# A change to a kernel

A Trainium2 kernel in Tile. Each change is traced through the code before it is run; then its result is given, and at the end why.

## The inputs

From the reference program:

~~~python
D_MODEL = 2048
BATCH = 1
SEQ = 256
DEPTH = 1
N_META = 16
HEAD_DIM = 64
ATTN_WIDTH = D_MODEL // 2
N_HEADS = ATTN_WIDTH // HEAD_DIM
N_KV_HEADS = N_HEADS // 4
KV_GROUP = N_HEADS // N_KV_HEADS
KV_WIDTH = N_KV_HEADS * HEAD_DIM
SSM_WIDTH = D_MODEL - ATTN_WIDTH
SSM_GROUP_CH = 16
SSM_GROUPS = SSM_WIDTH // SSM_GROUP_CH
SSM_STATE = 64
WINDOW = 128
BLOCK = 128
PAD = BLOCK - N_META
D_FF = 4 * D_MODEL
IN_WIDTH = ATTN_WIDTH + 2 * KV_WIDTH + SSM_WIDTH
NORM_EPS = 1e-6
NEG_INF = -1e30
STEP_MIN = 1e-3
STEP_MAX = 1e-1
_first_inputs = first_inputs
_narrow_inputs = first_inputs
GRID_W = 64
CTX_LEN = 256
BRANCH_WIDTH = 1024
N_BRANCH = 3
HY_WIDTH = BRANCH_WIDTH
HY_ORDER = 2
HY_CONV = 3
HY_EMB = 33
HY_BANDS = (HY_EMB - 1) // 2
HY_FILTER_HIDDEN = 64
HY_DECAY_TARGET = 1e-2
HY_FAST_DECAY = 0.3
HY_SLOW_DECAY = 1.5
HG_HEADS = 8
HG_DK = 128
HG_DV = BRANCH_WIDTH // HG_HEADS
HG_FWIDTH = HG_HEADS * HG_DK
HG_WIDTH = HG_HEADS * HG_DV
HG_F_MIN = 1e-30
DN_QK_HEADS = 4
def setup_inputs(seed=0):
    out = dict(first_inputs(seed))
    for name, value in second_inputs(seed + 1).items():
        if name != "x":
            out[name + "_2"] = value
    return out
def setup_inputs(seed=0):
    import zlib
    import numpy as np
    out = dict(_drawn_inputs(seed))
    spreads = {}
    factors = {'ssm_lambda_re': 200.0,
     'c_ctx_2': 2.767,
     'ssm_lambda_im': 28.672,
     'ssm_log_step': 29.92,
     'ssm_b_re': 38.952,
     'ssm_b_im': 39.184,
     'ssm_c_re': 39.288,
     'ssm_c_im': 38.672}
    for name, (base, spread) in spreads.items():
        noise = np.random.default_rng([zlib.crc32(name.encode()), seed]).standard_normal(out[name].shape)
        drawn = base * np.exp(spread * noise) if base else spread * noise
        out[name] = __import__('jax').numpy.asarray(drawn.astype(out[name].dtype))
    for name, factor in factors.items():
        out[name] = (out[name] * factor).astype(out[name].dtype)
    return out
~~~

## The kernel

This version passes the check below. Parts that the changes do not touch are left out, as marked.

~~~python
import math
from contextlib import ExitStack, contextmanager
import numpy as np
import concourse.bass as bass
import concourse.tile as tile
from concourse import mybir
F32 = mybir.dt.float32
F32R = mybir.dt.float32r
I32 = mybir.dt.int32
AF = mybir.ActivationFunctionType
ALU = mybir.AluOpType
AX = mybir.AxisListType
PSUM = bass.MemoryType.PSUM
D = 2048
NT = 256
L1 = 272
RATES = (0.2, 0.3, 0.5, 0.5)
RATE_C = 0.26
MAGIC = 12582912.0
TWO_PI_IN = 6.283185
# ... lines 21 to 27 left out
class Vecs:
    def __init__(self):
        self.parts, self.at, self.n = [], {}, 0
    def add(self, name, a):
        a = np.asarray(a, np.float32)
        if a.shape[0] < 128:
            a = np.concatenate([a, np.zeros((128 - a.shape[0], a.shape[1]), np.float32)], 0)
        self.at[name] = (self.n, self.n + a.shape[1])
        self.parts.append(a)
        self.n += a.shape[1]
def layout(inp):
# ... lines 39 to 41 left out
    rep = lambda row: np.broadcast_to(row.reshape(1, -1), (128, row.size))
# ... lines 43 to 62 left out
    vec.add("sinks", rep(f["attn_sinks"][0]))
    st = lambda a: a.reshape(32, 128).T
    vec.add("lre", st(f["ssm_lambda_re"][0]))
    vec.add("lim", st(f["ssm_lambda_im"][0]))
    vec.add("lst", st(np.repeat(f["ssm_log_step"][0][:, None], 64, 1)))
    bc = {}
    for nm in ("re", "im"):
        b = f["ssm_b_" + nm][0].reshape(32, 2, 64, 16)
        bb = np.zeros((2, 64, 32, 2, 16), np.float32)
        c = f["ssm_c_" + nm][0].reshape(32, 2, 16, 64)
        cc = np.zeros((2, 64, 32, 2, 16), np.float32)
# ... lines 74 to 76 left out
        bc[nm] = (bb.reshape(128, 8, 128), cc.reshape(128, 8, 128))
    out["ssm_bc"] = np.stack([bc["re"][0], bc["im"][0], bc["re"][1], bc["im"][1]], 2).transpose(1, 0, 2, 3)
    w2 = f["w_in_2"][0]
    for nm_, lo, hi in (("ff", 0, 1024), ("fb", 1024, 2048), ("dk", 3072, 3584), ("dv", 3584, 4608),
                        ("hq", 4640, 5664), ("hg", 5664, 6688), ("dq", 6688, 7200), ("dz", 7200, 8224),
                        ("hy", 8224, 11296)):
        out["w2_" + nm_] = pack(w2[:, lo:hi], 8, 256)
# ... lines 84 to 93 left out
    cc = np.zeros((128, 16, 32), np.float32)
# ... lines 95 to 100 left out
    out["hy_w3"] = np.concatenate([f["hy_filt_w3_2"][0], np.zeros((64, 4096), np.float32)], 0)
    fw = np.zeros((128, 128), np.float32)
# ... lines 103 to 109 left out
    for j in range(3):
        vec.add(f"hcw{j}", cols(f["hy_conv_w_2"][0][j]))
    vec.add("hcb", cols(f["hy_conv_b_2"][0]))
    for nm_ in "qkv":
        for j in range(3):
            vec.add(f"dc{nm_}{j}", cols(f[f"dn_conv_{nm_}_2"][0][j]))
    vec.add("hgw", f["hg_norm_w_2"][0][:, None])
    vec.add("dnw", f["dn_norm_w_2"][0][:, None])
    vec.add("alog", np.concatenate([f["dn_a_log_2"][0].reshape(16), np.zeros(16, np.float32)])[:, None])
    vec.add("dtb", np.concatenate([f["dn_dt_bias_2"][0].reshape(16), np.zeros(16, np.float32)])[:, None])
    vec.add("lbl", np.concatenate([cols(f["hg_lb_logits_2"][d, 0]) for d in range(2)], 1))
    out["vecs"] = np.concatenate(vec.parts, 1)
# ... lines 122 to 137 stand in the diff
    cst.add("onecol", oc)
    i_ = np.arange(128)
    up = (i_[:, None] <= i_[None, :]).astype(np.float32)
    late.add("triu", up)
    late.add("tril", up.T)
    late.add("triu1", up - np.eye(128))
    late.add("tril1", up.T - np.eye(128))
    bm = np.zeros((128, 4, 32))
    for b in range(4):
        bm[32 * b:32 * b + 32, b] = 1
    late.add("blockmask", bm.reshape(128, 128))
    s_, t_ = np.arange(32)[:, None], np.arange(32)[None, :]
    lev = [((s_ // (2 * h)) == (t_ // (2 * h))) & ((s_ // h) % 2 == 0) & ((t_ // h) % 2 == 1) for h in (16, 8, 4, 2, 1)]
    for nm_, tr in (("mcf", False), ("mcb", True)):
        m = np.stack([(l.T if tr else l) for l in lev] + [s_ == t_], 1).astype(np.float32)
        late.add(nm_, np.tile(m.reshape(32, 192), (4, 1)))
    seg = np.zeros((2, 128, 7, 128), np.float32)
    j_ = i_[:, None]
    for li, h in enumerate((64, 32, 16, 8, 4, 2, 1)):
# ... lines 157 to 162 left out
    m_, ff_ = np.arange(128)[:, None], np.arange(128)[None, :]
    ang = [2 * np.pi * ((2 * m_ + e) * (2 * ff_ + 1) % 1024) / 1024 for e in range(2)]
    fwd = [g(a) for a in ang for g in (np.cos, np.sin)]
    out["dft"] = np.stack(fwd + [a.T * (2.0 / 512) for a in fwd], 1)
    L = 256
    t1 = np.linspace(0.0, 1.0, L, dtype=np.float32)[:, None]
    a1 = np.float32(2.0 * math.pi / L) * np.arange(L, dtype=np.float32)[:, None]
    bands = np.linspace(1e-4, 15, 16, dtype=np.float32)[None, :]
    feats = np.concatenate([t1, np.cos(bands * a1), -np.sin(bands * a1)], -1)
    late.add("feats", feats.T)
    deltas = np.abs(np.linspace(math.log(1e-2) / 1.5, math.log(1e-2) / 0.3, 1024, dtype=np.float32))
    out["window"] = np.exp(-t1 * deltas[None, :]).reshape(128, 2, 1024)
    out["cst"] = np.concatenate(cst.parts, 1)
    out["late"] = np.concatenate(late.parts, 1)
    out = {k: np.ascontiguousarray(v, dtype=np.float32) for k, v in out.items()}
    return out, vec.at, (cst.at, late.at)
def emit(tc, I, out, vat, cat):
    nc = tc.nc
    ctx = ExitStack()
    V, A, T = nc.vector, nc.scalar, nc.tensor
    def pool(name, bufs, **kw):
        return ctx.enter_context(tc.tile_pool(name=name, bufs=bufs, **kw))
# ... lines 185 to 204 left out
    def behind(*ins):
        with ExitStack() as es:
            for i in ins:
                es.enter_context(tc.issue_after(i.ins))
            yield
    def dma(out_, in_):
        with band(-1):
            nc.sync.dma_start(out_, in_)
    cst_p = pool("cst", 1)
# ... lines 214 to 220 left out
    tp_p = pool("tp", 2, space=PSUM)
    ps1 = ExitStack()
    sm_p = ps1.enter_context(tc.tile_pool(name="sm1", bufs=1, space=PSUM))
    def tl(p, shape, tag, dt=F32):
        return p.tile(list(shape), dt, name=uid(tag), tag=tag)
    def psum(tag, shape):
        p = {"a": acc_p, "tp": tp_p, "sm": sm_p, "v": sm_p}[tag]
        return p.tile(list(shape), F32, name=uid("ps"), tag=tag)
    cst = tl(cst_p, [128, I["cst"].shape[1]], "cst")
    vec = tl(cst_p, [128, I["vecs"].shape[1]], "vec")
    p2 = ExitStack()
# ... lines 232 to 238 stand in the diff
    nx = tl(s1_p, [128, 2, D], "nx")
    meta = tl(s1_p, [16, D], "meta")
    dma(meta, I["meta"])
    for t in range(2):
        dma(nx[:, t], I["x"][t * 128:(t + 1) * 128])
    dma(cst, I["cst"])
    dma(vec, I["vecs"])
    late = [None]
    def C(name, a=0, b=None):
        src, at = (cst, cat[0]) if name in cat[0] else (late[0], cat[1])
        s, e = at[name]
        return src[:, s + a:(e if b is None else s + b)]
# ... lines 251 to 253 left out
    ident = C("ident")
    ones = C("ones")
    cvals = {}
    def cval(v):
        if v not in cvals:
            t = tl(cst_p, [128, 1], uid("cv"))
            V.memset(t, v)
            cvals[v] = t
        return cvals[v]
# ... lines 263 to 266 left out
    def drain():
        if side[0] is not None:
            for _ in side[0]:
# ... lines 270 to 281 left out
    def load_w(ap):
        for i in range(2):
            with band(0):
# ... lines 285 to 289 left out
                pace[1] = V.tensor_tensor(out=l, in0=w, in1=h.bitcast(F32), op=ALU.subtract)
                subs.append(pace[1])
# ... lines 292 to 298 left out
    def linear(xh, xl, W, ci, evict, toks=((0, 128), (128, 256)), kb0=0, nkb=None, mid=None):
# ... lines 300 to 302 left out
        def products(t, kb, i, h, l):
            lo, hi = toks[t]
            for j in range(2):
                k = kb * 4 + i * 2 + j
                hs, ls = h[:, j * 512:(j + 1) * 512], l[:, j * 512:(j + 1) * 512]
                mm = T.matmul(acc[t], xh[k][:, lo:hi], hs, start=(k == 0), stop=False)
                if t == 0 and j == 0:
                    prods.append(mm)
                T.matmul(acc[t], xh[k][:, lo:hi], ls, start=False, stop=False)
                T.matmul(acc[t], xl[k][:, lo:hi], hs, start=False, stop=(k == nk - 1))
        for kb in range(nkb):
            held = []
            for i, h, l in load_w(W[ci, kb0 + kb]):
# ... lines 316 to 318 left out
                else:
                    products(0, kb, i, h, l)
                    held.append((i, h, l))
# ... lines 322 to 331 left out
    def linear_t(xh, xl, W, ci, n, evict, mid=None):
# ... lines 333 to 335 left out
        for kb in range(nkb):
            for i, h, l in load_w(W[ci, kb]):
                for c in range(2):
                    for j in range(4):
                        k = kb * 8 + i * 4 + j
                        s = slice(j * 256 + c * 128, j * 256 + (c + 1) * 128)
                        mm = T.matmul(acc[c], h[:, s], xh[k][:, 0:n], start=(k == 0), stop=False)
                        if c == 0 and j == 0:
                            prods.append(mm)
# ... lines 345 to 351 left out
    def split(src, hi, lo, scale=None):
        if scale is None:
            A.activation(out=hi, in_=src, func=AF.Copy)
            V.tensor_tensor(out=lo, in0=src, in1=hi.bitcast(F32), op=ALU.subtract)
        else:
            A.activation(out=hi, in_=src, func=AF.Copy, scale=scale)
            V.scalar_tensor_tensor(out=lo, in0=src, scalar=scale, in1=hi.bitcast(F32),
                                   op0=ALU.mult, op1=ALU.subtract)
# ... lines 360 to 362 left out
    def rstd_of(ss, n, eps, p=128):
        A.activation(out=ss, in_=ss, func=AF.Sqrt, scale=1.0 / n, bias=cval(eps)[:p])
        V.reciprocal(out=ss, in_=ss)
    def norm_tokens(src, dst, ss, junk, p=128):
        A.activation(out=junk[:p], in_=src, func=AF.Square, accum_out=ss)
        rstd_of(ss, D, 1e-6, p)
        V.tensor_scalar(out=dst, in0=src, scalar1=ss, scalar2=None, op0=ALU.mult)
    def transpose_in(src, hi, lo, gcol, k, tag="a"):
        n = sum(p for _, p in src)
        ps = psum(tag, [128, n])
        o = 0
        for ap, p in src:
            T.transpose(ps[:, o:o + p], ap[:, k * 128:(k + 1) * 128], ident[:p, :p])
# ... lines 376 to 378 left out
    def ada_steps(p, row, dst, j0, n):
# ... lines 380 to 382 left out
        for at, (i, j) in enumerate(steps):
            own = wa_p[0] is not None
            if j == 0:
# ... lines 386 to 388 left out
                with ExitStack() as es:
                    if i and own:
                        es.enter_context(tc.issue_after(pace[0].ins))
                    nc.sync.dma_start(cb, I["cvec"][row, i * 1024:(i + 1) * 1024].partition_broadcast(128))
# ... lines 393 to 396 left out
            while at + len(ahead) < min(at + 1 + own, len(steps)):
                i_, j_ = steps[at + len(ahead)]
                w = tl(wa_p[0], [128, 1024], "wa") if own else tl(wr_p, [128, 1024], "w")
                with ExitStack() as es:
                    if own:
                        es.enter_context(tc.issue_after(pace[0].ins))
                    nc.sync.dma_start(w, I["w_ada"][j0 - 32 + j_][:, i_ * 1024:(i_ + 1) * 1024])
                ahead.append(w)
            w = ahead.pop(0)
            with ExitStack() as es:
                if own:
                    es.enter_context(tc.issue_after(pace[1].ins))
# ... lines 409 to 412 left out
        V.tensor_tensor(out=o, in0=part[:, :, 0], in1=part[:, :, 1], op=ALU.add)
        V.tensor_tensor(out=o, in0=o, in1=VC("b_ada", j0, j0 + n), op=ALU.add)
        if j0 <= 64 < j0 + n:
            V.tensor_scalar(out=dst[:, 64:80], in0=dst[:, 64:80], scalar1=1.0, scalar2=None, op0=ALU.add)
    def ada_both(p, dsts):
        cT = tl(p, [128, 16, 32], "cT")
        nc.sync.dma_start(cT.rearrange("p k c -> p (k c)"), I["ccol"])
        A.activation(out=cT, in_=cT, func=AF.Silu)
        for s in range(4):
            ps = psum("tp", [128, 256])
            for k in range(16):
                w = tl(wr_p, [128, 1024], "w")
                nc.sync.dma_start(w, I["w_ada0"][s, k])
# ... lines 426 to 432 left out
            for b in range(2):
                T.transpose(pt[:, b], ev[:, b * 128:(b + 1) * 128], ident)
            pair = lambda a: a.rearrange("p (g b) -> p g b", b=2)
            for r, dst in enumerate(dsts):
# ... lines 437 to 441 left out
    def modulate_in(src, dst, sc, sh, k, ks=None):
        ks = k if ks is None else ks
        ps = psum("a", [128, NT])
        for t in range(2):
            T.transpose(ps[:, t * 128:(t + 1) * 128], src[t][:, ks * 128:(ks + 1) * 128], ident)
        m = tl(stg_p, [128, 512], "stg")
        if k % 2:
            A.activation(out=m[:, :NT], in_=ps, func=AF.Identity, scale=sc, bias=sh)
        else:
            V.tensor_scalar(out=m[:, :NT], in0=ps, scalar1=sc, scalar2=sh, op0=ALU.mult, op1=ALU.add)
        split(m[:, :NT], dst[0][k][:, :NT], dst[1][k][:, :NT])
    junk = tl(s1_p, [128, D], "junk")
    ss = tl(s1_p, [128, 3], "ss")
    norm_tokens(meta, meta, ss[:16, 2:3], junk, 16)
    for t in range(2):
        norm_tokens(nx[:, t], nx[:, t], ss[:, t:t + 1], junk)
    hT = xT_tiles("A", 16, L1)
    for k in range(16):
# ... lines 460 to 466 stand in the diff
    def ts(o, i, s1, op0, s2=None, op1=None):
        if op1 is None:
            V.tensor_scalar(out=o, in0=i, scalar1=s1, scalar2=None, op0=op0)
        else:
            V.tensor_scalar(out=o, in0=i, scalar1=s1, scalar2=s2, op0=op0, op1=op1)
    def tt(o, a, b, op):
        V.tensor_tensor(out=o, in0=a, in1=b, op=op)
    def stt(o, a, s, b, op0, op1):
        V.scalar_tensor_tensor(out=o, in0=a, scalar=s, in1=b, op0=op0, op1=op1)
    def poly(o, xx, coef):
        ts(o, xx, coef[-1], ALU.mult, coef[-2], ALU.add)
        for cf in coef[-3::-1]:
            tt(o, o, xx, ALU.mult)
            ts(o, o, cf, ALU.add)
    def exp_parts(a, nm_):
        n, r, p, q, tmp = (st(f"{nm_}{s}") for s in "nrpqt")
        ac = st(nm_ + "c")
        ts(ac, a, -127.0 * math.log(2.0), ALU.max, 127.4 * math.log(2.0), ALU.min)
        ts(n, ac, 1.0 / math.log(2.0), ALU.mult, MAGIC, ALU.add)
        ts(n, n, MAGIC, ALU.subtract)
        stt(r, n, -0.693359375, ac, ALU.mult, ALU.add)
        stt(r, n, 2.12194440e-4, r, ALU.mult, ALU.add)
        poly(q, r, [1.0] + [1.0 / math.factorial(i) for i in range(2, 9)])
        tt(q, q, r, ALU.mult)
        ni = tl(sp_p, [128, NS], nm_ + "i", I32)
        ts(ni, n, 127.0, ALU.add)
        ts(ni, ni, 23, ALU.logical_shift_left)
        V.tensor_copy(p, ni.bitcast(F32))
        return p, q
    def mexp(a, nm_):
        p, q = exp_parts(a, nm_)
        e = st(nm_ + "e")
        stt(e, q, 1.0, p, ALU.add, ALU.mult)
        m = st(nm_ + "m")
        tt(m, q, p, ALU.mult)
        ts(p, p, 1.0, ALU.subtract)
# ... lines 503 to 505 left out
    delta, _ = mexp(VC("lst"), "es")
    are, th = st("are"), st("th")
    tt(are, lre, delta, ALU.mult)
    tt(th, lim, delta, ALU.mult)
    rdec, em1 = mexp(are, "er")
    n1, b1 = st("n1"), st("b1")
    ts(n1, th, 1.0 / (2 * math.pi), ALU.mult, MAGIC, ALU.add)
    ts(n1, n1, MAGIC, ALU.subtract)
# ... lines 514 to 516 left out
    stt(b1, n1, -c1, th, ALU.mult, ALU.add)
    stt(b1, n1, -c2, b1, ALU.mult, ALU.add)
    stt(b1, n1, -c3, b1, ALU.mult, ALU.add)
    turn = st("turn")
    ts(turn, b1, 1.0 / (2 * math.pi), ALU.mult)
    hb, h2, sn, cs = st("hb"), st("h2"), st("sn"), st("cs")
    ts(hb, b1, 0.5, ALU.mult)
# ... lines 524 to 527 left out
    mr, mi, den, sr, si, t0 = (st(n) for n in ("mr", "mi", "den", "sr", "si", "t0"))
    tt(t0, sn, rdec, ALU.mult)
    tt(mr, t0, sn, ALU.mult)
    stt(mr, mr, -2.0, em1, ALU.mult, ALU.add)
    tt(mi, t0, cs, ALU.mult)
    ts(mi, mi, 2.0, ALU.mult)
    tt(den, lre, lre, ALU.mult)
    tt(t0, lim, lim, ALU.mult)
    tt(den, den, t0, ALU.add)
    V.reciprocal(out=den, in_=den)
    tt(sr, mr, lre, ALU.mult)
    tt(t0, mi, lim, ALU.mult)
    tt(sr, sr, t0, ALU.add)
    tt(sr, sr, den, ALU.mult)
    tt(si, mi, lre, ALU.mult)
# ... lines 543 to 616 stand in the diff
    ride(ada_both(cb_p, (mod, modc)), 2.0)
    uu = []
    for ci in range(4):
        def ev(j, ps):
            u = tl(act_p, [128, L1], f"Bl{8 + ci * 2 + j}")
            A.activation(out=u, in_=ps, func=AF.Copy)
            uu.append(u)
        linear_t(hT[0], hT[1], I["w_u"], ci, L1, ev)
    p3 = ExitStack()
    at_p = p3.enter_context(tc.tile_pool(name="at", bufs=1))
    aw_p = p3.enter_context(tc.tile_pool(name="aw", bufs=2))
    aw1_p = p3.enter_context(tc.tile_pool(name="aw1", bufs=1))
    def head_norm(ps, p, nh, dst):
        sq = tl(aw1_p, [128, 512], "sq")
        s_ = tl(aw_p, [128, 8], "hss")
        A.activation(out=sq[:p, :nh * 64], in_=ps, func=AF.Square)
        V.tensor_reduce(out=s_[:p, :nh], in_=sq[:p, :nh * 64].rearrange("p (h d) -> p h d", d=64),
                        axis=AX.X, op=ALU.add)
# ... lines 635 to 639 left out
        else:
            V.tensor_tensor(out=dst, in0=ps.rearrange("p (h d) -> p h d", d=64),
                            in1=s_[:p, :nh].unsqueeze(2).to_broadcast([p, nh, 64]), op=ALU.mult)
    kp = [[tl(act_p, [128, 192], f"Bh{8 + 4 * t + v}") for v in range(4)] for t in range(2)]
    kp_m = tl(at_p, [16, 4, 192], "kp2")
    kp.append([kp_m[:, v] for v in range(4)])
# ... lines 646 to 649 left out
    kT = [[tl(act_p, [128, L1], f"Bl{v * 2 + h}") for h in range(2)] for v in range(4)]
# ... lines 651 to 653 left out
        A.activation(out=vv[t][:p], in_=ps[:, 256:512], func=AF.Copy)
    linear(hT[0], hT[1], I["w_kv"], 0, ev_kv, toks3)
    def turn_k():
        for v in range(4):
            for h in range(2):
                with band(0):
                    ps = psum("a", [128, L1])
                    for t, (lo, hi) in enumerate(toks3):
                        p = hi - lo
                        T.transpose(ps[:, lo:hi], kp[t][v][:p, 64 - 64 * h:192 - 64 * h], ident[:p, :p])
                    A.activation(out=kT[v][h], in_=ps, func=AF.Copy)
    gq = tl(at_p, [128, 1], "gq")
    stt(gq, VC("qg"), 0.125, VC("kg"), ALU.mult, ALU.mult)
    qT = [tl(act_p, [128, NT], f"Bh{j}") for j in range(8)]
    qn = [tl(cb_p, [128, 2, 8, 64], f"gh{i}") for i in range(2)]
    def turn_q(ci):
        for j in range(4):
            with band(0):
                ps = psum("a", [128, NT])
                for t in range(2):
                    T.transpose(ps[:, t * 128:(t + 1) * 128],
                                qn[ci][:, t, 2 * j:2 * j + 2].rearrange("p h d -> p (h d)"), ident)
                A.activation(out=qT[ci * 4 + j], in_=ps, func=AF.Copy, scale=gq)
    for ci in range(2):
        def ev_q(t, ps):
            head_norm(ps, 128, 8, qn[ci][:, t])
        linear(hT[0], hT[1], I["w_q"], ci, ev_q, ((16, 144), (144, 272)),
               mid=turn_k if ci == 0 else lambda: turn_q(0))
    drain()
    ctxT = xT_tiles("A", 16, NT)
    for i in range(2):
        with band(0):
            cx = []
            for t in range(2):
                c_ = tl(wr_p, [128, 1024], "w")
                nc.sync.dma_start(c_, I["ctx"][t * 128:(t + 1) * 128, i * 1024:(i + 1) * 1024])
                cx.append(c_)
# ... lines 691 to 693 left out
    def spill_t(wname, xT, dst, mid=None, cis=None):
        W = I[wname]
# ... lines 696 to 703 left out
    def spill_i(xT, dst):
        for ci in range(2):
# ... lines 706 to 710 left out
            linear(xT[0], xT[1], I["w2_hi"], ci, ev)
    def spill_ab(xT, dst):
        ps = psum("a", [32, NT])
        with band(0):
            w = tl(wr_p, [128, 1024], "w")
            nc.sync.dma_start(w[:, 0:512], I["w2_ab"][0, 0])
# ... lines 717 to 719 left out
            subs.append(V.tensor_tensor(out=l[:, :512], in0=w[:, :512], in1=h[:, :512].bitcast(F32),
                                        op=ALU.subtract))
        with band(2):
            for k in range(16):
                sl = slice(k * 32, k * 32 + 32)
                mm = T.matmul(ps, h[:, sl], xT[0][k][:, 0:NT], start=(k == 0), stop=False)
                if k == 0:
                    prods.append(mm)
# ... lines 728 to 735 left out
    cd = {n: scratch("c" + n, [r, NT]) for n, r in (("ff", 1024), ("fb", 1024), ("dk", 512), ("dv", 1024), ("ab", 32))}
# ... lines 737 to 743 left out
    def attend(v, t):
        nk = 144 if t == 0 else L1
        dist = C("dist0") if t == 0 else C("dist1")
        S = tl(aw_p, [128, 4, L1], "S")
        for g in range(4):
# ... lines 749 to 752 left out
            stt(S[:, g, :nk], dist, -slope, ps, ALU.mult, ALU.add)
        m = tl(aw_p, [128, 4], "m")
        V.tensor_reduce(out=m, in_=S[:, :, :nk], axis=AX.X, op=ALU.max)
        sk = VC("sinks", v * 4, v * 4 + 4)
        tt(m, m, sk, ALU.max)
        es = tl(aw_p, [128, 4], "es")
        tt(es, sk, m, ALU.subtract)
        A.activation(out=es, in_=es, func=AF.Exp)
        ts(m, m, -1.0, ALU.mult)
        den = tl(aw_p, [128, 4], "den")
        for g in range(4):
            last = A.activation(out=S[:, g, :nk], in_=S[:, g, :nk], func=AF.Exp, bias=m[:, g:g + 1],
                                accum_out=den[:, g:g + 1])
        tt(den, den, es, ALU.add)
        V.reciprocal(out=den, in_=den)
        tt(S[:, :, :nk], S[:, :, :nk], den.unsqueeze(2).to_broadcast([128, 4, nk]), ALU.mult)
        groups = [(0, 16, 2), (16, 144, 0)] + ([(144, 272, 1)] if t else [])
        pts = []
        for i, (lo, hi, _) in enumerate(groups):
            p = hi - lo
            ps = psum("tp", [128, 4, 128])
            for g in range(4):
                T.transpose(ps[:p, g], S[:, g, lo:hi], ident)
            pt = tl(aw1_p, [128, 4, 128], f"pt{i}")
            A.activation(out=pt[:p], in_=ps[:p], func=AF.Copy)
            pts.append(pt)
        o = psum("tp", [128, 2, 128])
        for i, (lo, hi, tv) in enumerate(groups):
# ... lines 781 to 786 left out
        return last
    for c in range(8):
        ssm_tile(c, uu[c])
        last_exp = attend(c // 2, c % 2)
    with behind(last_sin[0], last_exp):
        for c in range(8):
            A.activation(out=gel[c], in_=gel[c], func=AF.Gelu_apprx_tanh)
    mixT = ([], [])
    def chan_norm(src, goff, gname):
        ps = psum("tp", [128, NT])
        for c in range(8):
# ... lines 798 to 804 stand in the diff
            tt(src[c], src[c], rs, ALU.mult)
            mixT[0].append(tl(act_p, [128, NT], f"Bh{goff + c}", F32R))
            mixT[1].append(tl(act_p, [128, NT], f"Bl{goff + c}", F32R))
            split(src[c], mixT[0][-1], mixT[1][-1], VC(gname, c, c + 1))
    spill_t("w2_fb", ctxT, cd["fb"], cis=(0, 1))
    gh = [tl(cb_p, [128, 4, NT], f"gh{i}", F32R) for i in range(2)]
    gh = [gh[c // 4][:, c % 4] for c in range(8)]
    gl = [tl(act_p, [128, NT], f"Bl{8 + c}", F32R) for c in range(8)]
    for c in range(8):
        split(gel[c], gh[c], gl[c])
    for ci in range(4):
        def ev_g(j, ps):
            c = ci * 2 + j
            sg = tl(aw_p, [128, NT], "sg")
            A.activation(out=sg, in_=ps, func=AF.Sigmoid, bias=VC("b_glu", c, c + 1))
            tt(gel[c], sg, gel[c], ALU.mult)
        linear_t(gh, gl, I["w_glu"], ci, NT, ev_g)
    spill_t("w2_fb", ctxT, cd["fb"], cis=(2, 3))
# ... lines 823 to 825 left out
    p2.close()
    ps1.close()
    sm_p = pool("sm", 3, space=PSUM)
    late_p = pool("late", 1)
    late[0] = tl(late_p, [128, I["late"].shape[1]], "late")
    nc.sync.dma_start(late[0], I["late"])
    xres_p = pool("xres", 1)
    x = tl(xres_p, [128, 2, D], "x")
    nc.sync.dma_start(x, I["x"].rearrange("(t p) d -> p t d", p=128))
# ... lines 835 to 842 left out
    h2T = xT_tiles("A", 16, NT)
# ... lines 844 to 849 left out
    for ci in range(4):
# ... lines 851 to 854 left out
        linear(mixT[0], mixT[1], I["w_out"], ci, ev_o)
        if ci:
            turn_h(ci - 1)
    with band(0):
        V.tensor_reduce(out=rs2, in_=ss, axis=AX.X, op=ALU.add)
        rstd_of(rs2, D, 1e-6)
        rsb = tl(st_p, [128, NT], "rsb")
        ps = psum("sm", [128, NT])
        for t in range(2):
            dg = tl(stg_p, [128, 512], "stg")
            ts(dg[:, :128], ident, rs2[:, t:t + 1], ALU.mult)
            T.matmul(ps[:, t * 128:(t + 1) * 128], ones, dg[:, :128], start=True, stop=True)
        A.activation(out=rsb, in_=ps, func=AF.Copy)
    def mlp(xT, Wu, Wd, evd, scale=None, mid=None, after=None):
        for g in range(4):
            hid = ([], [])
            def ev(j, ps):
                r = tl(mw_p, [128, NT], "r")
                A.activation(out=r, in_=ps, func=AF.Relu)
                if scale is not None:
                    tt(r, r, scale, ALU.mult)
                A.activation(out=r, in_=r, func=AF.Square)
                k = len(hid[0])
                hid[0].append(tl(act_p, [128, NT], f"Bh{k}", F32R))
                hid[1].append(tl(act_p, [128, NT], f"Bl{k}", F32R))
# ... lines 880 to 889 left out
    wa_p[0] = es_wa.enter_context(tc.tile_pool(name="wa", bufs=2))
# ... lines 891 to 896 left out
                uT.extend(xT_tiles("A", 16, NT))
# ... lines 898 to 902 left out
    mlp(h2T, I["w_up"], I["w_down"], down_1, scale=rsb,
# ... lines 904 to 907 left out
    tt(lb, VC("lbl"), VC("lbl"), ALU.subtract)
    A.activation(out=lb, in_=lb, func=AF.Exp)
    V.reciprocal(out=omlb, in_=lb)
    tt(lb, lb, omlb, ALU.mult)
    tt(lb, lb, lb, ALU.subtract)
    ts(omlb, lb, -1.0, ALU.mult, 1.0, ALU.add)
    def gla_gates(xs, hb, nh):
        for d, lf, kk, sm in xs:
            A.activation(out=lf, in_=kk, func=AF.Sigmoid)
            A.activation(out=kk, in_=kk, func=AF.Sigmoid, scale=-1.0)
        for d, lf, kk, sm in xs:
            for h in range(nh):
                c = slice(d * 8 + hb + h, d * 8 + hb + h + 1)
                ts(lf[:, h], lf[:, h], omlb[:, c], ALU.mult, lb[:, c], ALU.add)
                ts(kk[:, h], kk[:, h], omlb[:, c], ALU.mult)
            ts(sm, lf, 2.0 ** -50, ALU.min, 2.0 ** 50, ALU.mult)
            ts(sm, sm, 1e-30 * 2.0 ** 50, ALU.max)
            ts(lf, lf, 2.0 ** -50, ALU.max)
        for d, lf, kk, sm in xs:
            A.activation(out=lf, in_=lf, func=AF.Ln)
            A.activation(out=sm, in_=sm, func=AF.Ln)
            tt(lf, lf, sm, ALU.add)
# ... lines 930 to 932 left out
    def excl_scan(o, g, rev, n):
        if rev:
            V.memset(o[:, n - 1:n], 0.0)
            V.tensor_tensor_scan(out=o[:, n - 2::-1], data0=one_b.to_broadcast([128, n - 1]), data1=g[:, n - 1:0:-1],
                                 initial=0.0, op0=ALU.mult, op1=ALU.add)
        else:
            V.memset(o[:, 0:1], 0.0)
            V.tensor_tensor_scan(out=o[:, 1:n], data0=one_b.to_broadcast([128, n - 1]), data1=g[:, 0:n - 1],
                                 initial=0.0, op0=ALU.mult, op1=ALU.add)
    S0g = [scratch("S0g", [128, 1024]) for _ in range(2)]
    def gla_context():
        es = ExitStack()
        p = es.enter_context(tc.tile_pool(name="glac", bufs=1))
        k_p = es.enter_context(tc.tile_pool(name="glak", bufs=2))
        NH = 4
        for hb in range(0, 8, NH):
            v = tl(p, [128, 2, NH * 128], "v")
            dma(v, cd["hi"][:, hb * 128:(hb + NH) * 128].rearrange("(t p) c -> p t c", p=128))
            xs = []
            for d in range(2):
                t3 = [tl(p, [128, NH, NT], f"{n}{d}") for n in ("lf", "kk", "sm")]
                dma(t3[1], heads_of(cd["ff" if d == 0 else "fb"], hb, NH))
                xs.append((d, *t3))
            gla_gates(xs, hb, NH)
            for d, lf, kk, ex in xs:
# ... lines 958 to 961 left out
                so = psum("sm", [128, NH, 128])
                for h in range(NH):
                    ps = psum("tp", [128, 2, 128])
                    for t in range(2):
                        T.transpose(ps[:, t], kk[:, h, t * 128:(t + 1) * 128], ident)
# ... lines 967 to 972 left out
                dma(S0g[d][:, hb * 128:(hb + NH) * 128], sg)
# ... lines 974 to 976 left out
    def conv_silu(p, o, src, r0, wname, wcol, row, at=None):
        a = tl(p, [128, NT], "cin")
        dma(a, src[r0:r0 + 128])
        w = [VC(f"{wname}{j}", wcol, wcol + 1) for j in range(3)]
        with place(subs, at):
            ts(o, a, w[1], ALU.mult)
        av = a.rearrange("p (r t) -> p r t", t=row)
        ov = o.rearrange("p (r t) -> p r t", t=row)
        stt(ov[:, :, 1:], av[:, :, :-1], w[0], ov[:, :, 1:], ALU.mult, ALU.add)
        stt(ov[:, :, :-1], av[:, :, 1:], w[2], ov[:, :, :-1], ALU.mult, ALU.add)
        A.activation(out=o, in_=o, func=AF.Silu)
        return o
    def l2n(p, pk, xs, scales, at=None):
        n = len(xs)
        ps = psum("sm", [n, NT])
        for j, a in enumerate(xs):
            sq = tl(pk, [128, NT], "cin")
            A.activation(out=sq, in_=a, func=AF.Square)
            with place(prods, at):
                T.matmul(ps, C("onecol", 7 - j, 7 - j + n), sq, start=(j == 0), stop=(j == n - 1))
        r = tl(p, [8, NT], "l2r")
        A.activation(out=r[:n], in_=ps, func=AF.Sqrt, bias=cval(1e-6)[:n])
        V.reciprocal(out=r[:n], in_=r[:n])
# ... lines 1000 to 1006 left out
    def delta_gates(p, pk, src, at=None):
# ... lines 1008 to 1010 left out
        A.activation(out=be, in_=ab, func=AF.Sigmoid)
        ts(ab, ab, VC("dtb")[:32], ALU.add)
        e, q, z = (tl(p, [32, NT], n) for n in ("dge", "dgq", "dgz"))
        A.activation(out=e, in_=ab, func=AF.Abs)
        A.activation(out=e, in_=e, func=AF.Exp, scale=-1.0)
        ts(q, e, 2.0, ALU.add)
        V.reciprocal(out=q, in_=q)
# ... lines 1018 to 1023 left out
        A.activation(out=na, in_=VC("alog")[:32], func=AF.Exp)
        ts(e, e, na, ALU.mult, -1.0, ALU.mult)
        gb = tl(pk, [128, 2, 2, 32], "gb")
        ps = psum("tp", [128, 2, 2, 32])
# ... lines 1028 to 1031 left out
        A.activation(out=gb, in_=ps, func=AF.Copy)
# ... lines 1033 to 1036 left out
        ps = psum("tp", [128, 3, 2, 2, 8])
# ... lines 1038 to 1041 left out
        A.activation(out=ec, in_=ps, func=AF.Exp)
# ... lines 1043 to 1048 left out
    def block_inverse(p, MX, XT, KD, pacer):
        P = 8 * KD
# ... lines 1051 to 1058 left out
        h_ = P // 2
# ... lines 1060 to 1071 left out
        for d in range(2):
            xa, xb = (X, U) if d == 0 else (U, X)
            ps_ = slice(d * h_, (d + 1) * h_)
# ... lines 1075 to 1114 left out
    def delta_heads(p, pk, src, h0, nh, gates, row, S_in, S_out, tb, pacer, at=None):
# ... lines 1116 to 1142 left out
        for d in (1, 0):
            tri = C(("triu", "tril")[d]).unsqueeze(1).to_broadcast([128, 4, 128])
            for hq in range(0, nh, 4):
                gm2 = tl(p, [128, 2, 4, 128], "T4c")
                for c in range(2):
                    hs = slice(d * 8 + h0 + hq, d * 8 + h0 + hq + 4)
# ... lines 1149 to 1154 left out
                    for h in range(4):
                        k = d * KD + (hq + h) * 2 + c
                        jj = (hq + h) // 2
# ... lines 1158 to 1183 left out
        for step in range(2):
            for j in range(nk):
                for d in range(2):
# ... lines 1187 to 1207 left out
                    if full:
                        vb = tb([128, 2, 128], "vb")
                        for h in range(2):
                            A.activation(out=vb[:, h], in_=pv[:, h], func=AF.Copy,
                                         scale=be[:, c, d * 8 + hj + h:d * 8 + hj + h + 1])
# ... lines 1213 to 1238 left out
    def delta_context():
# ... lines 1240 to 1247 left out
        def tb(shape, name):
# ... lines 1249 to 1273 left out
    def branch_in(b, h, ps, w, gate):
# ... lines 1275 to 1277 left out
        g_ = gate if len(ps.shape) == 2 else gate.rearrange("p (m e) -> p m e", e=2)
# ... lines 1279 to 1305 left out
    def delta_x():
# ... lines 1307 to 1314 left out
        def tb(shape, name):
# ... lines 1316 to 1329 left out
    def gla_x():
        es = ExitStack()
        pc = es.enter_context(tc.tile_pool(name="glx", bufs=1))
# ... lines 1333 to 1358 left out
        for h in range(8):
# ... lines 1360 to 1382 left out
            for step in range(2):
                for d in range(2):
# ... lines 1385 to 1395 left out
                    P = tl(p2_, [128, 128], "P")
# ... lines 1397 to 1418 left out
                    for b0 in (0, 64):
                        l_, h_ = slice(b0, b0 + 32), slice(b0 + 32, b0 + 64)
                        if d == 1:
                            l_, h_ = h_, l_
                        pairs.append((l_, h_))
                        T.matmul(F[l_, h_], E[:, 1, l_], qE[:, 1, h_], start=True, stop=True)
                    for i in range(6):
                        for b in range(4):
                            s_ = slice(32 * b, 32 * b + 32)
                            g_ = slice(t * 128 + 32 * b, t * 128 + 32 * b + 32)
# ... lines 1429 to 1460 left out
    def sin_act64(p, o, ps, bias):
        tf = tl(act_p, [64, NT], "g2")
        rr = tl(act_p, [64, NT], "g3")
        b2 = tl(p, [64, 1], "snb")
        ts(b2, bias[:64], 1.0 / (2 * math.pi), ALU.mult)
        A.activation(out=tf, in_=ps, func=AF.Identity, scale=1.0 / (2 * math.pi), bias=b2)
        ts(rr, tf, MAGIC, ALU.add)
        stt(rr, rr, MAGIC, tf, ALU.subtract, ALU.subtract)
        A.activation(out=o[:64], in_=rr, func=AF.Sin, scale=-TWO_PI_IN)
    def hyena_x():
        es = ExitStack()
        pc = es.enter_context(tc.tile_pool(name="hyc", bufs=1))
# ... lines 1473 to 1480 left out
        ps = psum("tp", [64, NT])
# ... lines 1482 to 1485 left out
        ps = psum("tp", [64, NT])
        T.matmul(ps, VC("fw2"), h1, start=True, stop=True)
        sin_act64(p, hid, ps, VC("fb2"))
        def product(ps, f, hi, lo, start, stop):
            T.matmul(ps, dh[:, f], hi, start=start, stop=False)
            T.matmul(ps, dh[:, f], lo, start=False, stop=False)
            T.matmul(ps, dl[:, f], hi, start=False, stop=stop)
# ... lines 1493 to 1591 left out
                yT.extend(xT_tiles("A", 16, NT))
# ... lines 1593 to 1627 left out
    mr = [tl(st_p, [128, 2, 2], "mr") for _ in range(2)]
# ... lines 1629 to 1643 left out
    for c in range(4):
        cs1 = slice(c * 512, (c + 1) * 512)
        gate1 = row_of(grow[0][cs1])
        def ev1(t, ps):
            s_ = x[:, t, cs1]
            g_ = tl(stg_p, [128, 512], "stg")
# ... lines 1650 to 1656 left out
    u2T = xT_tiles("A", 16, NT)
# ... lines 1658 to 1670 left out
    def turn_u2(c):
# ... lines 1672 to 1675 left out
        br = row_of(I["rows"][1][c * 512:(c + 1) * 512])
# ... lines 1677 to 1688 left out
    A.activation(out=rowsr, in_=rows2, func=AF.Copy)
# ... lines 1690 to 1697 left out
    def out_chunk(c, g):
# ... lines 1699 to 1714 left out
        def ev(t, ps):
            s_ = x[:, t, cs]
            g_ = tl(stg_p, [128, 512], "stg")
# ... lines 1718 to 1726 left out
        ps = psum("tp", [64, 2, 128])
# ... lines 1728 to 1733 left out
        A.activation(out=nrT, in_=ps, func=AF.Copy)
# ... lines 1735 to 1756 left out
~~~

## The check

Each version is built for the chip and then run in the instruction-level simulator with its race detector on. The run must end, and the outputs must be finite and agree with the reference within bounds. A version can fail by a data race, a semaphore race, a deadlock, NaN or inf, wrong values, a read of memory that it has not written, or a refusal by the build. The simulator fills memory that was never written with NaN and refuses most reads of bytes that still belong to an earlier tile. Tile gives a tile its slot at its first write; tiles of one tag take their slots in the order in which the code first writes them, while other ready work may be reordered; a deadlock over slots is found when the kernel is built.

## Change 1, to the kernel above

~~~diff
--- before.py
+++ after.py
@@ -122,16 +122,16 @@
     cst, late = Vecs(), Vecs()
     cst.add("ident", np.eye(128))
     cst.add("ones", np.ones((128, 128)))
-    cst.add("tcen", rep(np.arange(L1) - 136.0))
+    cst.add("tcen", rep(np.arange(0, L1, 4) - 136.0))
     q = np.arange(NT)[:, None] + 16
     k = np.arange(L1)[None, :]
     band = (k <= q) & ((q - k < 128) | (k < 16))
     dist = np.where(band, q - k, 1e33)
     cst.add("dist0", dist[:128, :144])
     cst.add("dist1", dist[128:])
-    rm = np.zeros((128, 4))
+    rm = np.zeros((128, 2))
     for j in range(4):
-        rm[32 * j:32 * j + 32, j] = 1
+        rm[32 * j:32 * j + 32, j % 2] = 1
     cst.add("rowmask", rm)
     oc = np.zeros((128, 15))
     oc[:, 7] = 1
@@ -232,7 +232,6 @@
     sp_p = p2.enter_context(tc.tile_pool(name="ssmc", bufs=1))
     tab_p = p2.enter_context(tc.tile_pool(name="tab", bufs=2))
     tf_p = p2.enter_context(tc.tile_pool(name="tf", bufs=1))
-    sw_p = p2.enter_context(tc.tile_pool(name="sw", bufs=1))
     cb_p = p2.enter_context(tc.tile_pool(name="cb", bufs=1))
     p1 = ExitStack()
     s1_p = p1.enter_context(tc.tile_pool(name="s1", bufs=1))
@@ -460,7 +459,7 @@
         transpose_in([(meta, 16), (nx[:, 0], 128), (nx[:, 1], 128)], hT[0], hT[1], VC("nmg", k, k + 1), k, "tp")
     p1.close()
     t_p = p2.enter_context(tc.tile_pool(name="t", bufs=3))
-    pr_p = p2.enter_context(tc.tile_pool(name="pr", bufs=6))
+    sw_p = p2.enter_context(tc.tile_pool(name="sw", bufs=1))
     NS = 32
     def st(tag):
         return tl(sp_p, [128, NS], tag)
@@ -543,74 +542,129 @@
     tt(t0, mr, lim, ALU.mult)
     tt(si, si, t0, ALU.subtract)
     tt(si, si, den, ALU.mult)
+    def cst4(tag):
+        return tl(sp_p, [128, 4, NS], tag)
+    pwr, npi, npr, sgr, sgi, nsi = (cst4(n) for n in ("pwr", "npi", "npr", "sgr", "sgi", "nsi"))
+    ts(pwr[:, 0], mr, 1.0, ALU.add)
+    ts(npi[:, 0], mi, -1.0, ALU.mult)
+    def cmul(outr, outi, ar, ai, br, bi):
+        tt(outr, ar, br, ALU.mult)
+        tt(t0, ai, bi, ALU.mult)
+        tt(outr, outr, t0, ALU.subtract)
+        tt(outi, ar, bi, ALU.mult)
+        tt(t0, ai, br, ALU.mult)
+        tt(outi, outi, t0, ALU.add)
+    for q in range(1, 4):
+        h_ = (q - 1) // 2
+        cmul(pwr[:, q], npi[:, q], pwr[:, h_], npi[:, h_], pwr[:, q - 1 - h_], npi[:, q - 1 - h_])
+    ts(npr, pwr, -1.0, ALU.mult)
+    V.tensor_copy(sgr[:, 0], sr)
+    ts(nsi[:, 0], si, -1.0, ALU.mult)
+    for j in range(1, 4):
+        cmul(sgr[:, j], nsi[:, j], sr, nsi[:, 0], pwr[:, j - 1], npi[:, j - 1])
+    ts(sgi, nsi, -1.0, ALU.mult)
+    r4 = st("r4")
+    tt(r4, rdec, rdec, ALU.mult)
+    tt(r4, r4, r4, ALU.mult)
     gel = [tl(act_p, [128, NT], f"g{c}") for c in range(8)]
-    def rotation(s):
-        tf = tl(tf_p, [128, L1], "tf")
-        rr = tl(tf_p, [128, L1], "rr")
-        cos = tl(tab_p, [128, L1], "cos")
-        sin = tl(tab_p, [128, 2, L1], "sin")
-        sc = turn[:, s:s + 1]
-        A.activation(out=tf, in_=C("tcen"), func=AF.Copy, scale=sc)
-        A.activation(out=rr, in_=C("tcen"), func=AF.Identity, scale=sc, bias=cval(MAGIC))
-        stt(rr, rr, MAGIC, tf, ALU.subtract, ALU.subtract)
-        A.activation(out=sin[:, 0], in_=rr, func=AF.Sin, scale=-TWO_PI_IN)
-        A.activation(out=sin[:, 1], in_=rr, func=AF.Sin, scale=TWO_PI_IN)
-        A.activation(out=rr, in_=rr, func=AF.Abs)
+    NK = L1 // 4
+    dec = tl(sp_p, [128, 2, 2, 2, NK], "dec")
+    nc.gpsimd.memset(dec, 0.0)
+    def rotation(c):
+        tf = tl(tf_p, [128, 4, NK], "tf")
+        rr = tl(tf_p, [128, 2, 2 * NK], "rr")
+        cos = tl(tab_p, [128, 2, 2 * NK], "cos")
+        sin = tl(tab_p, [128, 2, 2, 2 * NK], "sin")
+        tt(tf, C("tcen").unsqueeze(1).to_broadcast([128, 4, NK]),
+           turn[:, 4 * c:4 * c + 4].unsqueeze(2).to_broadcast([128, 4, NK]), ALU.mult)
+        tf2, rr2 = tf.rearrange("p g k -> p (g k)"), rr.rearrange("p b k -> p (b k)")
+        A.activation(out=rr2, in_=tf2, func=AF.Identity, bias=cval(MAGIC))
+        stt(rr2, rr2, MAGIC, tf2, ALU.subtract, ALU.subtract)
+        A.activation(out=sin[:, :, 0], in_=rr, func=AF.Sin, scale=-TWO_PI_IN)
+        A.activation(out=sin[:, :, 1], in_=rr, func=AF.Sin, scale=TWO_PI_IN)
+        A.activation(out=rr2, in_=rr2, func=AF.Abs)
         last_sin[0] = A.activation(out=cos, in_=rr, func=AF.Sin, scale=-TWO_PI_IN, bias=cval(math.pi / 2))
         return sin, cos
     last_sin = [None]
     tables = [rotation(0)]
     def ssm_tile(c, u):
-        bcw = tl(sw_p, [128, 4, 4, 32], "bcw")
-        dma(bcw, I["ssm_bc"][c].rearrange("p k (a b) -> p k a b", a=4))
+        bcw = tl(sw_p, [128, 4, 128], "bcw")
+        dma(bcw, I["ssm_bc"][c])
         Br, Bi, Cr, Ci = (bcw[:, i] for i in range(4))
-        sB = {n: tl(sw_p, [128, 4, 32], "sB" + n) for n in ("re", "im")}
-        bt = tl(sw_p, [128, 4, 32], "bt")
-        bc = lambda a: a[:, 4 * c:4 * c + 4].unsqueeze(2).to_broadcast([128, 4, 32])
-        tt(sB["re"], Br, bc(sr), ALU.mult)
-        tt(bt, Bi, bc(si), ALU.mult)
-        tt(sB["re"], sB["re"], bt, ALU.subtract)
-        tt(sB["im"], Bi, bc(sr), ALU.mult)
-        tt(bt, Br, bc(si), ALU.mult)
-        tt(sB["im"], sB["im"], bt, ALU.add)
-        nC = tl(sw_p, [128, 2, 4, 32], "nC")
-        A.activation(out=nC, in_=bcw[:, 2:4], func=AF.Copy, scale=-1.0)
-        nCr, nCi = nC[:, 0], nC[:, 1]
-        ps = psum("sm", [128, 2, 128])
-        for i, nm_ in enumerate(("re", "im")):
-            T.transpose(ps[:, i], sB[nm_].rearrange("p a b -> p (a b)"), ident)
-        lB = tl(sw_p, [128, 4, 2, 128], "lB")
-        for j in range(4):
-            A.activation(out=lB[:, j], in_=ps, func=AF.Copy, scale=C("rowmask", j, j + 1))
+        over = lambda w: w.rearrange("p (g e) -> p g e", g=4)
+        TB = tl(sw_p, [128, 2, 4, 128], "TB")
+        TC = tl(sw_p, [128, 2, 5, 128], "TC")
+        def product(o, x, f):
+            fb = f[:, :, 4 * c:4 * c + 4].unsqueeze(3).to_broadcast([128, 4, 4, 32])
+            tt(o.rearrange("p j (g e) -> p j g e", g=4), over(x).unsqueeze(1).to_broadcast([128, 4, 4, 32]), fb, ALU.mult)
+        def table(o, x0, f0, x1, f1):
+            tb = tl(t_p, [128, 2, 2, 2 * NK], "t").rearrange("p a b k -> p (a b k)")[:, 0:512]
+            tb = tb.rearrange("p (j e) -> p j e", j=4)
+            product(o, x0, f0)
+            product(tb, x1, f1)
+            tt(o, o, tb, ALU.add)
+        table(TB[:, 0], Br, sgr, Bi, nsi)
+        table(TB[:, 1], Br, sgi, Bi, sgr)
+        ps = psum("v", [128, 2, 512])
+        lB = tl(sw_p, [128, 2, 2, 512], "lB")
+        for i in range(2):
+            for j in range(4):
+                T.transpose(ps[:, i, j * 128:(j + 1) * 128], TB[:, i, j], ident)
+            for a in range(2):
+                A.activation(out=lB[:, a, i], in_=ps[:, i], func=AF.Copy, scale=C("rowmask", a, a + 1))
+        sin, cos = tables.pop(0)
+        if c + 1 < 8:
+            tables.append(rotation(c + 1))
+        v = psum("v", [128, 2, 512])
+        for a in range(2):
+            for i in range(2):
+                for j in range(4):
+                    for b in range(2):
+                        g = slice(64 * b, 64 * b + 64)
+                        o = i * 2 * NK + a * NK
+                        T.matmul(v[:, b, o:o + NK], lB[g, a, i, j * 128:(j + 1) * 128], u[g, 3 - j::4],
+                                 start=(j == 0), stop=(j == 3))
+        v = v[:, :, 0:4 * NK].rearrange("p b (i k) -> p b i k", i=2)
+        cos2 = cos.unsqueeze(2).to_broadcast([128, 2, 2, 2 * NK])
+        z, t1 = (tl(t_p, [128, 2, 2, 2 * NK], "t") for _ in range(2))
+        tt(z, v, cos2, ALU.mult)
+        tt(t1, v[:, :, ::-1], sin, ALU.mult)
+        tt(z, z, t1, ALU.add)
+        for b in range(2):
+            A.activation(out=dec[:, b, :, :, 1:], in_=r4[:, 4 * c + 2 * b:4 * c + 2 * b + 2].unsqueeze(1).unsqueeze(3)
+                         .to_broadcast([128, 2, 2, NK - 1]), func=AF.Copy)
+        z1 = z.rearrange("p b i k -> p (b i k)")
+        V.tensor_tensor_scan(out=z1, data0=dec.rearrange("p b i a k -> p (b i a k)"), data1=z1, initial=0.0,
+                             op0=ALU.mult, op1=ALU.add)
+        A.activation(out=TC[:, 0, 0], in_=Cr, func=AF.Copy)
+        A.activation(out=TC[:, 1, 0], in_=Ci, func=AF.Copy, scale=-1.0)
+        table(TC[:, 0, 1:5], Cr, pwr, Ci, npi)
+        table(TC[:, 1, 1:5], Cr, npi, Ci, npr)
+        hs, t2 = (tl(t_p, [128, 2, 2, 2 * NK], "t") for _ in range(2))
+        tt(hs, z, cos2, ALU.mult)
+        tt(t2, z[:, :, ::-1], sin, ALU.mult)
+        tt(hs, hs, t2, ALU.subtract)
+        kps = psum("sm", [128, 4, 32])
+        for i in range(2):
+            for g in range(4):
+                g_ = slice(32 * g, 32 * g + 32)
+                T.matmul(kps[g_], TB[:, i, 0, g_], TC[:, i, 0:4, g_], start=(i == 0), stop=(i == 1))
+        KT = tl(sw_p, [128, 4, 32], "KT")
+        A.activation(out=KT, in_=kps, func=AF.Copy)
         yps = psum("sm", [128, NT])
-        terms = []
-        for j in range(4):
-            terms.append([])
-            s = 4 * c + j
-            sin, cos = tables.pop(0)
-            if s + 1 < NS:
-                tables.append(rotation(s + 1))
-            v = psum("v", [128, 2, 512])[:, :, 0:L1]
+        y4 = yps.rearrange("p (k q) -> p k q", q=4)
+        u4 = u.rearrange("p (k q) -> p k q", q=4)[:, 4:]
+        for t in range(4):
+            for g in range(4):
+                g_ = slice(32 * g, 32 * g + 32)
+                T.matmul(y4[g_, :, t:], KT[g_, t], u4[g_, :, 0:4 - t], start=(t == 0), stop=False)
+        for q in range(4):
             for i in range(2):
-                T.matmul(v[:, i], lB[:, j, i], u, start=True, stop=True)
-            cos2 = cos.unsqueeze(1).to_broadcast([128, 2, L1])
-            z, t1 = (tl(t_p, [128, 2, L1], "t") for _ in range(2))
-            tt(z, v, cos2, ALU.mult)
-            tt(t1, v[:, ::-1], sin, ALU.mult)
-            tt(z, z, t1, ALU.add)
-            r = rdec[:, s:s + 1].to_broadcast([128, L1])
-            for i in range(2):
-                V.tensor_tensor_scan(out=z[:, i], data0=r, data1=z[:, i], initial=0.0, op0=ALU.mult, op1=ALU.add)
-            pc, ps_ = (tl(pr_p, [128, 2, NT], "pr") for _ in range(2))
-            tt(pc, z[:, :, 16:], cos2[:, :, 16:], ALU.mult)
-            tt(ps_, z[:, :, 16:], sin[:, 0:1, 16:].to_broadcast([128, 2, NT]), ALU.mult)
-            for i, (pr, w) in enumerate(((pc[:, 0], Cr), (pc[:, 1], nCi), (ps_[:, 0], nCi), (ps_[:, 1], nCr))):
-                terms[-1].append((w[:, j], pr))
-            if j % 2:
-                for i in range(4):
-                    for jj in (j - 1, j):
-                        w, pr = terms[jj][i]
-                        T.matmul(yps[32 * jj:32 * jj + 32, :], w, pr, start=(i == 0), stop=(i == 3))
+                for g in range(4):
+                    g_ = slice(32 * g, 32 * g + 32)
+                    o = (g % 2) * NK
+                    T.matmul(y4[g_, :, q], TC[:, i, q + 1, g_], hs[:, g // 2, i, o + 3:o + NK - 1], start=False,
+                             stop=(q == 3 and i == 1))
         stt(gel[c], u[:, 16:], VC("ssm_d", c, c + 1), yps, ALU.mult, ALU.add)
     modc = tl(cb_p, [128, 32], "modc")
     mod = tl(cst_p, [128, 96], "mod")
@@ -798,7 +852,7 @@
             sq = tl(aw1_p, [128, 512], "sq")
             A.activation(out=sq[:, :NT], in_=src[c], func=AF.Square)
             T.matmul(ps, ones, sq[:, :NT], start=(c == 0), stop=(c == 7))
-        rs = tl(aw_p, [128, NT], "rs")
+        rs = tl(aw1_p, [128, NT], "rs")
         A.activation(out=rs, in_=ps, func=AF.Sqrt, scale=1.0 / 1024, bias=cval(1e-6))
         V.reciprocal(out=rs, in_=rs)
         for c in range(8):
~~~

### Trace

1. The hunks, in order.
- `tcen` shrinks to 68 columns, values 4k − 136.
- `rowmask` becomes [128, 2]; column a is 1 on 32-row blocks j with j % 2 = a.
- `sw_p` opens after `p1.close()`; `pr_p` is gone.
- New tables `pwr, npi, npr, sgr, sgi, nsi` ([128, 4, 32]), `r4`, and `dec` ([128, 2, 2, 2, 68]), zeroed on GpSimd.
- `rotation` runs per tile c, for four states.
- `ssm_tile` is rewritten as a scan in steps of 4 tokens. PSUM tag "v" holds `ps`, then `v`; tag "sm" holds `kps`, then `yps`. Tag "t" now has six tiles per call.
- `rs` moves to `aw1_p` (bufs=1).

2. Are the tables right? λ = (1 + mr) + i·mi. `pwr[:,0]`, `npi[:,0]` hold conj(λ). For q = 1, 2, 3 `h_` is 0, 0, 1, so the products are 0·0, 0·1, 1·1: conj λ², λ³, λ⁴. `(sgr, nsi)[j]` = conj(σ·λ^j). `TB[:,0]` = Br·sgr − Bi·sgi, `TB[:,1]` = Br·sgi + Bi·sgr, which is σλ^j·B. `TC[:,0,q+1]` = Re(C·λ^(q+1)) and `TC[:,1,q+1]` = Cr·npi + Ci·npr = −Im(C·λ^(q+1)). Slot 0 is Cr and −Ci. Every slot is written before use. λ is now formed as `mr + 1.0`, an absolute error near 1e-7 on the decay.

3. Do tokens line up? `u[g, 3 - j::4]` has 68 elements for each j, token 4k+3−j, weight λ^j, so `v[k]` is the input to the state at token 4k+3. The angle at k is turn·(4k − 136), advancing 4·turn per step, matching `r4` = rdec⁴. A constant offset cancels between the rotation and its inverse. `z` = (cos·v0 + sin·v1, cos·v1 − sin·v0), `hs` = (cos·z0 − sin·z1, cos·z1 + sin·z0): inverse rotations. Output column 4k'+q is token 4(k'+4)+q; the prior state has k = k'+3, and `o + 3:o + NK - 1` gives 64 entries, k = 3..66. The in-block term `y4[g_, :, t:]` takes `u4[g_, :, 0:4 - t]` with lag t. Indices agree.

4. Does the one long scan leak between segments? `dec[..., 0]` stays 0 from `nc.gpsimd.memset(dec, 0.0)`; the activation writes only `1:`. Layout (b i a k) is 544 long, as is `z1`, and state 4c+2b+a gets `r4[:, 4c+2b+a]`. In `tf`, g = 2b+a flattens to the same (b, a·k) order as `rr`. Each of the eight segments restarts at 0.

5. Tag "t", three slots, allocation order tb1, tb2, z, t1, tb3, tb4, hs, t2. Write order: tb1, tb2, z, t1, tb3, tb4, hs, t2, the same. z needs no release beyond the previous call. t1 takes tb1's or the free slot. tb3 needs tb2 released (read already). tb4 needs t1 or tb3 released; both are read earlier. hs and t2 live with z: three slots exactly, tb3 and tb4 released by their adds. The next call's tb1 waits for t2 or z, whose readers are earlier Vector ops. No cycle forms.

6. Tags "v" and "sm", one slot each. `ps` is released by the four `lB` activations, then `v` is written. `kps` is released by the `KT` copy, before `yps`'s first matmul, which reads `KT` anyway. Size of "v" stays [128, 2, 512], two banks. `rs` in a one-slot pool: its readers precede the next call's write in code order. Closed.

7. Accumulation into `v`. Bank b is `v[:, b]`. Group (a, i) uses columns 0, 136, 68, 204 onward, four matmuls each, in turn. A later `start=True` clears only bits of finished groups, and the data stay. The reads cover 0:272, all written. Row tile b (partitions 64b, K = 64) writes only bank b, so the two row tiles never share a bank. The mask leaves, within rows 64b..64b+63, only block 2b+a. Correct.

8. `kps`: `T.matmul(kps[g_], TB[:, i, 0, g_], TC[:, i, 0:4, g_], ...)` has K = 128, M = 32, N = 128. All operands start at partition 0, one row tile; each g is a column tile in its own quadrant, with `start` at i = 0 clearing only that quadrant. Legal, and the sum over i gives Re(Cλ^t σB).

9. The in-block matmuls: `T.matmul(y4[g_, :, t:], KT[g_, t], u4[g_, :, 0:4 - t], ...)`. `KT[g_]` and `u4[g_]` start at partition 32g, so g selects row tile 32g, and the output quadrant is g. For t = 0 the four matmuls are tiles (0,0), (32,32), (64,64), (96,96), all into `yps`, one tile of 1 KiB per partition, one bank. No data dependency links them, and they sit back to back on TensorE. The Trainium skill, "TensorE: Matmul & The Clock Gate", states that matmuls in distinct row groups run concurrently, starting about 4 ns apart. The Trainium skill, "PSUM — Partial Sum Buffer", quotes AWS: column tiles may share a bank on disjoint partitions, but different row tiles may not access one bank at once, and software must synchronise them. Its measurement of the error was for one bank × quadrant; these four differ in quadrant, so this place alone rests on the AWS wording, which is stated per bank.

10. Is the same quadrant also reached from two row tiles? The last four matmuls of step 9 (t = 3) come from row tiles 0, 32, 64, 96 into quadrants 0..3. Next come `T.matmul(y4[g_, :, q], TC[:, i, q + 1, g_], hs[...])` with K = 128 from partition 0, into the same bank and quadrants. Matmuls start and end in program order, but that is not exclusion; Tile gives two TensorE instructions queue order only. The K = 128 matmuls use all array rows, a different tiling, so this pair is less clear than step 9. No line puts a wait between either set.

11. Written-bits of `yps`: t = 0 covers all 256 columns of quadrant g with `start=True`; every later matmul adds with bits set. The `stt` into `gel[c]` reads fully written data. Values would be right absent a collision.

12. Space: `pr_p` (6 × 2 KiB) leaves; `sw_p` holds bcw 2 KiB, TB 4, TC 5, lB 8, KT 0.5 KiB, against about 8 before; `dec` and tables add 5 KiB; `tab`, `tf` shrink. The total cannot be formed from printed lines. Operands with zero-step broadcasts stay at 4 to 5 dims; the `dec` activation merges to 4.

13. Weighing. Arithmetic, slots and written-bits close. The old code wrote `yps` only with K = 128 matmuls as column tiles. The new code writes one bank from four row tiles with nothing but queue order, on every call from c = 0. The distinct quadrants leave room for a pass; the fault expected first is a PSUM bank conflict at the `KT` matmuls. A build refusal of an operand or of space is a lesser chance.

Verdict before the run: it fails with a data race (chance of passing: 40 in 100).

### Result

The version passed the check. It also gave the right result on a Trainium2 chip.

## Why change 1 passed

A near version failed with a data race:

~~~text
PsumBankConflict: PSUM bank conflict (core 0): PE WRITE(ps717_3918) and the earlier PE WRITE(ps717_3918) both use PSUM bank 5, partitions 0-31, and nothing orders them: the earlier instruction is PE instruction #257 and engine PE is only synchronized with PE instructions through #232. PSUM collision: two Tensor Engine matmuls from different row tiles (stationary operands at SBUF partitions 0 and 32, tiling mode 32x128) write the same PSUM bank quadrant (partitions 0-127 and 0-127) without ordering. The PE array runs different row tiles of one tiling mode concurrently; on trn2 this is NRT error 1004 (PSUM_COLLISION) at 4 or more fp32 columns per matmul and silently wrong sums at 1-2 columns.
[cut]
~~~

From that version to this one:

~~~diff
--- before.py
+++ after.py
@@ -130,4 +130,8 @@
     cst.add("dist0", dist[:128, :144])
     cst.add("dist1", dist[128:])
+    rm = np.zeros((128, 2))
+    for j in range(4):
+        rm[32 * j:32 * j + 32, j % 2] = 1
+    cst.add("rowmask", rm)
     oc = np.zeros((128, 15))
     oc[:, 7] = 1
@@ -603,9 +607,10 @@
         table(TB[:, 1], Br, sgi, Bi, sgr)
         ps = psum("v", [128, 2, 512])
-        lB = tl(sw_p, [128, 2, 512], "lB")
+        lB = tl(sw_p, [128, 2, 2, 512], "lB")
         for i in range(2):
             for j in range(4):
                 T.transpose(ps[:, i, j * 128:(j + 1) * 128], TB[:, i, j], ident)
-            A.activation(out=lB[:, i], in_=ps[:, i], func=AF.Copy)
+            for a in range(2):
+                A.activation(out=lB[:, a, i], in_=ps[:, i], func=AF.Copy, scale=C("rowmask", a, a + 1))
         sin, cos = tables.pop(0)
         if c + 1 < 8:
@@ -616,7 +621,7 @@
                 for j in range(4):
                     for b in range(2):
-                        g = slice(64 * b + 32 * a, 64 * b + 32 * a + 32)
+                        g = slice(64 * b, 64 * b + 64)
                         o = i * 2 * NK + a * NK
-                        T.matmul(v[:, b, o:o + NK], lB[g, i, j * 128:(j + 1) * 128], u[g, 3 - j::4],
+                        T.matmul(v[:, b, o:o + NK], lB[g, a, i, j * 128:(j + 1) * 128], u[g, 3 - j::4],
                                  start=(j == 0), stop=(j == 3))
         v = v[:, :, 0:4 * NK].rearrange("p b (i k) -> p b i k", i=2)
@@ -848,5 +853,5 @@
             A.activation(out=sq[:, :NT], in_=src[c], func=AF.Square)
             T.matmul(ps, ones, sq[:, :NT], start=(c == 0), stop=(c == 7))
-        rs = tl(aw_p, [128, NT], "rs")
+        rs = tl(aw1_p, [128, NT], "rs")
         A.activation(out=rs, in_=ps, func=AF.Sqrt, scale=1.0 / 1024, bias=cval(1e-6))
         V.reciprocal(out=rs, in_=rs)
~~~

The deciding rule is that two row tiles of one tiling mode collide when they write the same bank and the same 32-partition quadrant with nothing ordering them. The message says "the same PSUM bank quadrant". The Trainium skill, "PSUM — Partial Sum Buffer", measured the error per bank × quadrant.

The exposed place is the `v` matmuls, whose output covers all 128 partitions of bank `b`. The near version used `g = slice(64 * b + 32 * a, 64 * b + 32 * a + 32)`. For b = 0 that put row tiles 0 and 32 into one bank, which matches "partitions 0 and 32, tiling mode 32x128" and outputs "0-127 and 0-127". Partition 0 is a = 0, b = 0 and partition 32 is a = 1, b = 0, so the pair is one matmul from an a = 0 group and one from an a = 1 group.

Here `g = slice(64 * b, 64 * b + 64)` depends on `b` alone, so each bank has one row tile. The factor `scale=C("rowmask", a, a + 1)` zeroes the other 32 rows of `lB[g, a, i]`, which keeps the sum right.

The `KT[g_, t]` matmuls use four row tiles in one bank, but each writes only quadrant `g` of `y4[g_]`. The result on the chip was right with them.

The trace in hindsight. Step 9 read the code correctly but kept the place open as a risk: "these four differ in quadrant, so this place alone rests on the AWS wording, which is stated per bank". The verdict then set that per-bank quotation above the same page's measurement, which raised the error for row tiles writing one bank × quadrant. The printed code closes the question: `y4[g_, :, t:]`, `KT[g_, t]` and `u4[g_, ...]` share one `g_`, so among these matmuls each quadrant has a single row tile.

Step 10 left the K = 128 matmuls open. The measured collision concerns row tiles of one tiling mode, and a 128-row matmul is another mode, as the step noticed without closing it. Step 13 then forecast a conflict that neither step had shown.

Step 7 closed the real risk correctly. The counts in steps 2 to 8 hold on recount. Step 1 miscounts tag "t": a call makes eight tiles, four in `table` plus `z`, `t1`, `hs` and `t2`, as step 5 lists, not six. The KiB figures in step 12 hold, but `tab` and `tf` do not shrink: `tf`, `rr` and `cos` keep 272 elements per partition and `sin` keeps 544. The broadcast operands there have 3 or 4 dims, not 4 to 5. The passing version contains both suspected places, and neither failed.

To carry over. When a change splits matmuls into row tiles of K < 128, list for each one its row tile, bank and output quadrants. The reported conflict was two row tiles of one tiling mode on the same bank and quadrant; diagonal tiles that each write their own quadrant passed here, in the check and on the chip.
